# A change to a kernel

A Trainium2 kernel in Tile. Each change is traced through the code before it is run; then its result is given, and at the end why.

## The inputs

From the reference program:

~~~python
D_MODEL = 1024
BATCH = 1
SEQ = 512
DEPTH = 2
DEC_BATCH = 8
DEC_SEQ = 1
PAST_LEN = 2048
PAGE_SIZE = 128
N_A_LAYERS = DEPTH // 2
N_B_LAYERS = DEPTH - N_A_LAYERS
POOL_WINDOWS = (2, 4, 8, 16)
N_POOL_GROUPS = len(POOL_WINDOWS)
POOL_GROUP = D_MODEL // N_POOL_GROUPS
POOL_BUF = max(POOL_WINDOWS) - 1
HEAD_DIM = 64
N_HEADS = D_MODEL // HEAD_DIM
N_KV_HEADS = 4
GROUP = N_HEADS // N_KV_HEADS
KV_DIM = N_KV_HEADS * HEAD_DIM
WINDOW = 128
BLOCK = WINDOW
ROT_DIM = HEAD_DIM // 4
ROPE_THETA = 500000.0
D_FF = 2816
EPS = 1e-5
kernel_name = 'yoco_pool_swa_sink_macaron_step'
_drawn_inputs = setup_inputs
def setup_inputs(seed: int = 0) -> dict:
    key = jax.random.key(seed)
    ks = jax.random.split(key, 20)
    f32 = jnp.float32
    wb = min(WINDOW, PAST_LEN)
    nrm = lambda k, s, sc: jax.random.normal(k, s, f32) * sc
    return {
        'x_prompt': nrm(ks[0], (BATCH, SEQ, D_MODEL), 1.0),
        'x_sample': nrm(ks[1], (DEC_BATCH, DEC_SEQ, D_MODEL), 1.0),
        'state_pool': nrm(ks[2], (N_A_LAYERS, DEC_BATCH, POOL_BUF, D_MODEL), 1.0),
        'cache_k_win': nrm(ks[3], (DEC_BATCH, wb, N_KV_HEADS, HEAD_DIM), 1.0),
        'cache_v_win': nrm(ks[4], (DEC_BATCH, wb, N_KV_HEADS, HEAD_DIM), 1.0),
        'norm_g': 1.0 + nrm(ks[5], (DEPTH, 3, D_MODEL), 0.05),
        'ffn_w_gate': nrm(ks[6], (DEPTH, 2, D_MODEL, D_FF), D_MODEL ** -0.5),
        'ffn_w_up': nrm(ks[7], (DEPTH, 2, D_MODEL, D_FF), D_MODEL ** -0.5),
        'ffn_w_down': nrm(ks[8], (DEPTH, 2, D_FF, D_MODEL), D_FF ** -0.5),
        'pool_w': nrm(ks[9], (N_A_LAYERS, N_POOL_GROUPS, POOL_GROUP, POOL_GROUP), POOL_GROUP ** -0.5),
        'pool_scale': 1.0 + nrm(ks[10], (N_A_LAYERS, D_MODEL), 0.1),
        'kv_norm_g': 1.0 + nrm(ks[11], (D_MODEL,), 0.05),
        'w_kv': nrm(ks[12], (D_MODEL, 2 * KV_DIM), D_MODEL ** -0.5),
        'w_q': nrm(ks[13], (N_B_LAYERS, D_MODEL, N_HEADS * HEAD_DIM), D_MODEL ** -0.5),
        'w_o': nrm(ks[14], (N_B_LAYERS, N_HEADS * HEAD_DIM, D_MODEL), (N_HEADS * HEAD_DIM) ** -0.5),
        'attn_sinks': nrm(ks[15], (N_B_LAYERS, N_HEADS), 0.5),
        'final_norm_g': 1.0 + nrm(ks[16], (D_MODEL,), 0.05),
    }
def setup_inputs(seed=0):
    import zlib
    import numpy as np
    out = dict(_drawn_inputs(seed))
    spreads = {}
    factors = {'attn_sinks': 8.0}
    for name, (base, spread) in spreads.items():
        noise = np.random.default_rng([zlib.crc32(name.encode()), seed]).standard_normal(out[name].shape)
        drawn = base * np.exp(spread * noise) if base else spread * noise
        out[name] = __import__('jax').numpy.asarray(drawn.astype(out[name].dtype))
    for name, factor in factors.items():
        out[name] = (out[name] * factor).astype(out[name].dtype)
    return out
~~~

## The kernel

This version passes the check below. Parts that the changes do not touch are left out, as marked.

~~~python
import math
from contextlib import ExitStack
import numpy as np
import concourse.bass as bass
import concourse.tile as tile
from concourse import mybir
from concourse.masks import make_identity
from concourse._compat import with_exitstack
F32 = mybir.dt.float32
F32R = mybir.dt.float32r
I32 = mybir.dt.int32
AF = mybir.ActivationFunctionType
ALU = mybir.AluOpType
AX = mybir.AxisListType
P = 128
D = 1024
KT = 8
FF = 2816
SP = 512
NS = 8
TOK = SP + NS
TW = TOK + NS
H = TOK // 2
PARTS = (8, 8, 6)
LAG = 2
VLAG = 3
NH = 3
NPL = (4, 3, 2, 3)
HD = 64
NB = SP // P
WINS = (2, 4, 8, 16)
EPS = 1e-5
PAST = 2048
NEG = -1.0e30
C_MASK = 0
C_COS = C_MASK + 512
C_SIN = C_COS + TOK
C_SEL = C_SIN + TOK
C_AB = C_SEL + 32
C_END = C_AB + 2
B_G = 0
B_S = 512
B_T = 520
B_W = 776
def shape_constants():
    c = np.zeros((P, C_END), np.float32)
    q = np.arange(P)[:, None]
# ... lines 48 to 71 left out
    for gi, w in enumerate(WINS):
# ... lines 73 to 76 left out
        for b in range(NS):
            band[112 + b, gi, B_S + b] = 1.0 / w - 1.0
            band[120 + b, gi, B_S + b] = 1.0 / w
    return c, band
def rows(raw):
    return raw.rearrange("p k c -> p (k c)").rearrange("p (r k c) -> p r k c", r=2, k=KT)
class Weights:
    def __init__(self, nc, rawp, splp, chunks_ahead, ahead):
        self.nc, self.rawp, self.splp = nc, rawp, splp
        self.ca, self.ahead = chunks_ahead, ahead
        self.chunks, self.items = [], []
        self.nl = self.na = self.ns = self.ng = 0
        self.late = None
        self.pin = lambda ins: ins
    def chunk(self, *dmas):
        self.chunks.append([list(dmas), None, None])
        return len(self.chunks) - 1
    def piece(self, ch, view):
        self.items.append([ch, view, None])
    def last(self):
        if self.late is not None:
            self.piece(*self.late)
            self.late = None
    def load(self, i):
        while self.nl <= min(i, len(self.chunks) - 1):
            self.begin(len(self.chunks[self.nl][0]))
            self.nl += 1
    def begin(self, n):
        c = self.chunks[self.nl]
        if c[1] is None:
            c[1] = self.rawp.tile([P, KT, 256], F32, tag="raw", name=f"raw{self.nl}")
        for f in c[0][:n]:
            f(c[1])
        c[0] = c[0][n:]
    def add_up(self, i):
        while self.na <= min(i, len(self.chunks) - 1):
            c = self.chunks[self.na]
            if c[2]:
                c[2](c[1])
            self.na += 1
    def sums(self, ch, again):
        G, V, tmp = self.nc.gpsimd, self.nc.vector, {}
        def blk(raw, r, c):
            return rows(raw)[:, r - 1, 4 * c - 4 : 4 * c, :]
        def loaded(raw):
            s1 = self.splp.tile([P, 4, P], F32, tag="S", name="S", bufs=4)
            tmp[1] = s1
            again(s1)
            G.dma_start(s1, blk(raw, 2, 2), accum_op=ALU.add)
            G.dma_start(blk(raw, 2, 1), blk(raw, 1, 1), accum_op=ALU.add)
        self.chunks[ch][2] = loaded
        def s2(raw):
            V.tensor_tensor(blk(raw, 1, 1), blk(raw, 1, 1), tmp[1], op=ALU.add)
            return blk(raw, 1, 1)
        def s4(raw):
            V.tensor_tensor(blk(raw, 1, 2), blk(raw, 1, 2), blk(raw, 1, 1), op=ALU.add)
            return blk(raw, 1, 2)
        self.piece(ch, lambda raw: blk(raw, 1, 1))
        self.piece(ch, lambda raw: tmp[1])
        self.last()
        self.piece(ch, s2)
        self.piece(ch, lambda raw: blk(raw, 1, 2))
        self.piece(ch, s4)
        self.piece(ch, lambda raw: blk(raw, 2, 1))
        self.late = (ch, lambda raw: blk(raw, 2, 2))
    def _split(self, i):
        nc = self.nc
        while self.ns <= min(i, len(self.items) - 1):
            it = self.items[self.ns]
            self.load(it[0])
            self.add_up(it[0])
            src = it[1](self.chunks[it[0]][1])
            n = src.shape[1]
            wh = self.splp.tile([P, 4, P], F32R, tag="wh", name="wh")
            wl = self.splp.tile([P, 4, P], F32R, tag="wl", name="wl")
            dh, dl = wh[:, :n, :], wl[:, :n, :]
            if len(src.shape) == 4:
                dh = dh.rearrange("p k (e d) -> p k e d", e=2)
                dl = dl.rearrange("p k (e d) -> p k e d", e=2)
            self.pin(nc.scalar.activation(dh, src, AF.Copy))
            self.pin(nc.vector.tensor_tensor(dl, src, dh.bitcast(F32), op=ALU.subtract))
            it[2] = (wh, wl)
            held = any(c < it[0] for c, _, _ in self.items[self.ns + 1 : self.ns + 3])
            self.load(it[0] + self.ca - held)
            self.add_up(it[0] + 1)
            self.ns += 1
    def get(self):
        self._split(self.ng)
        w = self.items[self.ng][2]
        self.ng += 1
        return w
    def prefetch(self):
        self._split(self.ng - 1 + self.ahead)
@with_exitstack
def yoco_step(ctx, tc, ins, outs):
    nc = tc.nc
    (x_prompt, x_sample, state_pool, cache_k, cache_v, norm_g, w_gate, w_up, w_down, pool_w, pool_scale,
     kv_norm_g, w_kv, w_q, w_o, attn_sinks, final_norm_g, consts, bands) = ins
    y_prompt, y_sample, pool_prompt, pool_sample, k_win_p, v_win_p, k_win_s, v_win_s = outs
    V, S, T = nc.vector, nc.scalar, nc.tensor
    cp = ctx.enter_context(tc.tile_pool(name="cp", bufs=1))
    big = ctx.enter_context(tc.tile_pool(name="big", bufs=8))
    rawp = ctx.enter_context(tc.tile_pool(name="rawp", bufs=3))
    splp = ctx.enter_context(tc.tile_pool(name="splp", bufs=6))
    psp = ctx.enter_context(tc.tile_pool(name="psp", bufs=4, space=bass.MemoryType.PSUM))
    cnt = [0]
    def duo():
        cnt[0] += 1
        return psp.tile([P, 2, 512], F32, tag="ps", name=f"ps{cnt[0]}")
    def ps():
        return duo()[:, 0, :]
    def pair(tags, shape, dtype=F32R):
        return tuple(big.tile(shape, dtype, tag=t, name=t) for t in tags)
    XX, TT, HH = ("xh", "xl"), ("th", "tl"), ("hh", "hl")
    def split(dst, src, scale=None):
        hi, lo = dst
        if scale is None:
            S.activation(hi, src, AF.Copy)
            V.tensor_tensor(lo, src, hi.bitcast(F32), op=ALU.subtract)
        else:
            S.activation(hi, src, AF.Copy, scale=scale)
            V.scalar_tensor_tensor(lo, src, scale, hi.bitcast(F32), op0=ALU.mult, op1=ALU.subtract)
    def later(ins):
        return tc.keep_in_program_order(ins)
    W = Weights(nc, rawp, splp, 2, 5)
    def ld(dst, src):
        return lambda raw: later(nc.sync.dma_start(dst(raw), src))
    def plain(ch, kt, col):
        n = (kt + 1) // 2
        for k0, k1 in ((0, n), (n, kt)):
            W.piece(ch, lambda raw, k0=k0, k1=k1: raw[:, k0:k1, col : col + P])
            W.last()
    def plan_ffn(l, f):
        g3 = w_gate[l, f].rearrange("(k p) c -> p k c", p=P)
        u3 = w_up[l, f].rearrange("(k p) c -> p k c", p=P)
        d3 = w_down[l, f].rearrange("(k p) c -> p k c", p=P)
        t0 = 0
        for n in PARTS:
            for j in range(t0, t0 + n):
                c = slice(j * P, (j + 1) * P)
                cuts = ((0, 4), (4, 8)) if (l, f, j) == (0, 0, 0) else ((0, 8),)
                ch = W.chunk(
                    *[
                        ld(lambda raw, k=k, o=o: rows(raw)[:, o, k[0] : k[1], :], w3[:, k[0] : k[1], c])
                        for k in cuts
                        for o, w3 in ((0, g3), (1, u3))
                    ]
                )
                if j < NPL[2 * l + f]:
                    for k0 in (0, 4):
                        for o in (0, 1):
                            W.piece(ch, lambda raw, k0=k0, o=o: rows(raw)[:, o, k0 : k0 + 4, :])
                else:
                    W.sums(ch, ld(lambda t: t, u3[:, :4, c]))
            for c in range(4):
                ch = W.chunk(ld(lambda raw, n=n: raw[:, :n, :], d3[:, t0 : t0 + n, c * 256 : (c + 1) * 256]))
                plain(ch, n, 0)
                plain(ch, n, P)
            t0 += n
    plan_ffn(0, 0)
    plan_ffn(0, 1)
    kv3 = w_kv.rearrange("(k p) c -> p k c", p=P)
    for c in range(2):
        ch = W.chunk(ld(lambda raw: raw, kv3[:, :, c * 256 : (c + 1) * 256]))
        for k0 in (0, 4):
            for col in (0, P):
                W.piece(ch, lambda raw, k0=k0, col=col: raw[:, k0 : k0 + 4, col : col + P])
    plan_ffn(1, 0)
    wq5 = w_q[0].rearrange("(k p) (g e i d) -> p k g e i d", p=P, g=2, e=2, i=4)
    for t in range(0, 8, 2):
        gp, i = t // 4, t % 4
        ch = W.chunk(
            *[
                ld(
                    lambda raw, e=e: raw.rearrange("p k (e i d) -> p k e i d", e=2, i=2)[:, :, e],
                    wq5[:, :, gp, e, i : i + 2, :],
# ... lines 253 to 256 left out
        for j in range(2):
            for k0 in (0, 4):
                W.piece(
                    ch,
                    lambda raw, j=j, k0=k0: raw.rearrange("p k (e i d) -> p k e i d", e=2, i=2)[:, k0 : k0 + 4, :, j, :],
                )
    wo5 = w_o[0].rearrange("(g e i d) c -> e d g i c", g=2, e=2, i=4)
    for g in range(2):
        for c in range(2):
            half = lambda raw: raw.rearrange("p k c -> p (k c)").rearrange("p (k c) -> p k c", k=4)
            ch = W.chunk(
                *[
                    ld(
                        lambda raw, e=e: half(raw)[e * 64 : (e + 1) * 64],
                        wo5[e, :, g, :, c * 512 : (c + 1) * 512],
# ... lines 272 to 275 left out
            for m in range(4):
                W.piece(ch, lambda raw, m=m: half(raw)[:, :, m * P : (m + 1) * P])
    plan_ffn(1, 1)
    ident = cp.tile([P, P], F32, name="ident")
    make_identity(nc, ident)
    ones = cp.tile([P, P], F32, name="ones")
    V.memset(ones, 1.0)
    acc = cp.tile([P, TW], F32, name="acc")
    V.memset(acc[:, TOK:], 0.0)
    x = [cp.tile([P, TOK], F32, name=f"x{k}") for k in range(KT)]
    gT = cp.tile([P, 72], F32, name="gT")
    def gcol(n, k):
        return gT[:, n * 8 + k : n * 8 + k + 1]
    N_KV, N_FIN, N_PS = 6, 7, 8
    r_tok = cp.tile([P, 8], F32, name="r_tok")
    R = cp.tile([P, TOK], F32, name="R")
    def hcols(t, hf):
        return t[:, hf * H : (hf + 1) * H]
    def halves(t):
        return t.rearrange("p (h c) -> p h c", h=2)
    def square(k, pool, tag, order=lambda ins: ins):
        sq = pool.tile([P, TOK], F32, tag=tag, name="sq", bufs=1 if tag == "rp0" else 2)
        S.activation(sq, x[k], AF.Square)
        if k == 0:
            order(V.tensor_copy(acc[:, :TOK], sq))
        else:
            order(V.tensor_tensor(acc[:, :TOK], acc[:, :TOK], sq, op=ALU.add))
    pss_ = [None]
    nsb = [4]
    def rstd_tok(t0=0, t1=5):
        pss_[0] = duo()
        pss = pss_[0][:, 0, :]
        for t in range(t0, t1):
            lo = t * P if t < 4 else 400
            T.matmul(pss[:, t : t + 1], acc[:, lo : lo + P], ones[:, 0:1], start=True, stop=True)
        v, y, t_ = (cp.tile([P, 5], F32, tag=n, name=n)[:, t0:t1] for n in ("nv", "ny", "nt"))
# ... lines 312 to 314 left out
        for it in range(3):
            V.tensor_tensor(t_, y, y, op=ALU.mult)
            V.scalar_tensor_tensor(t_, t_, -0.5, v, op0=ALU.mult, op1=ALU.mult)
            o = r_tok[:, t0:t1] if it == 2 else y
            V.scalar_tensor_tensor(o, t_, 1.5, y, op0=ALU.add, op1=ALU.mult)
    def rstd_samples():
        pr2 = pss_[0][:, 0, 8 : 8 + NS]
        T.matmul(pr2, r_tok[:, 4:5].broadcast_to([P, P]), ident[:, 112:120], start=True, stop=True)
        S.copy(R[:, SP:], pr2)
    def rstd_all():
        pr, pr2 = pss_[0][:, 1, :], pss_[0][:, 0, 8 : 8 + NS]
        for t in range(4):
            T.matmul(
                pr[:, t * P : (t + 1) * P], r_tok[:, t : t + 1].broadcast_to([P, P]), ident, start=True, stop=True
            )
        T.matmul(pr2, r_tok[:, 4:5].broadcast_to([P, P]), ident[:, 112:120], start=True, stop=True)
        S.copy(R[:, :SP], pr)
        S.copy(R[:, SP:], pr2)
    def terms(w, xx):
        return ((w[0], xx[0]), (w[0], xx[1]), (w[1], xx[0]))
    def mm(w, kk, mov, banks, first, last, halves=(0, 1), pin=lambda ins: ins):
        for i, (a, b) in enumerate(terms(w, mov)):
            for hf in halves:
                ins = T.matmul(
                    banks[:, hf, :H],
                    a[:, kk, :],
                    hcols(b, hf),
                    start=(first and i == 0),
                    stop=(last and i == 2),
                )
                pin(ins)
    def mm_tile(mov, banks, prefetch=True):
        nk = len(mov)
        n = (nk + 1) // 2
        for k0, k1 in ((0, n), (n, nk)):
            w = W.get()
            if prefetch:
                W.prefetch()
            for k in range(k0, k1):
                mm(w, k - k0, mov[k], banks, k == 0, k == nk - 1)
    def product(mov, bank, more=False):
        w = W.get()
        W.prefetch()
        for kk in range(4):
            for i, (a, b) in enumerate(terms(w, mov[kk])):
                T.matmul(
                    bank[:, :H],
                    a[:, kk, :],
                    b,
                    start=(not more and kk == 0 and i == 0),
                    stop=(kk == 3 and i == 2),
                    skip_group_check=more,
                )
    def hidden(g, hs):
        hp = pair(hs.tags, [P, TOK])
        split(hp, g)
        hs.append(hp)
    class Hidden(list):
        def __init__(self, tags):
            self.tags = tags
    copied, there = [], [False]
    def known():
        there[0] = True
        while copied:
            copied.pop(0)()
    def plain_tile(tmp, mov, hs, hooks):
        pg, pu = duo(), duo()
        for k0 in (0, 4):
            for banks in (pg, pu):
                w = W.get()
                W.prefetch()
                for k in range(k0, k0 + 4):
                    mm(w, k - k0, mov[k], banks, k == 0, k == KT - 1)
                if hooks:
                    hooks.pop(0)()
        plain_end(tmp, pg, pu, hs)
    def plain_end(tmp, pg, pu, hs):
        g = tmp.tile([P, TOK], F32, tag="g", name="g")
        t = tmp.tile([P, TOK], F32, tag="t", name="t")
        if not there[0]:
            S.copy(halves(g), pg[:, :, :H])
            S.copy(halves(t), pu[:, :, :H])
            def rest():
                V.tensor_tensor(g, g, R, op=ALU.mult)
                S.activation(g, g, AF.Silu)
                V.scalar_tensor_tensor(g, t, -1.0, g, op0=ALU.mult, op1=ALU.mult)
                hidden(g, hs)
            copied.append(rest)
        else:
            V.tensor_tensor(halves(g), pg[:, :, :H], halves(R), op=ALU.mult)
            S.activation(t, g, AF.Silu)
# ... lines 406 to 408 left out
    def finish():
        if unfinished:
            unfinished.pop()()
    def strassen_tile(tmp, xx, tt, hs):
        B = lambda src, ks, hf: [tuple(hcols(z, hf) for z in src[k]) for k in ks]
        lo, up = range(4), range(4, 8)
        g = tmp.tile([P, TOK], F32, tag="g", name="g")
        t = tmp.tile([P, TOK], F32, tag="t", name="t")
        sa = tmp.tile([P, TOK], F32, tag="sa", name="sa")
        sb = tmp.tile([P, H], F32, tag="sb", name="sb", bufs=nsb[0])
# ... lines 419 to 433 left out
        def rest():
            V.tensor_tensor(hcols(g, 1), sb, hcols(t, 1), op=ALU.mult)
            product(B(tt, up, 1), a, True)
            V.tensor_tensor(hcols(g, 0), a[:, :H], hcols(t, 0), op=ALU.mult)
            hidden(g, hs)
        unfinished.append(rest)
    def sums(tmp, n, tt):
        for k in range(4):
            xa = tmp.tile([P, TOK], F32, tag="sa", name="xa")
            xb = tmp.tile([P, TOK], F32, tag="sa", name="xb")
            for kk, xn in ((k, xa), (k + 4, xb)):
                S.activation(xn, x[kk], AF.Copy, scale=gcol(n, kk))
            t12 = tmp.tile([P, TOK], F32, tag="sb", name="t12", bufs=nsb[0])
            t34 = tmp.tile([P, TOK], F32, tag="sb", name="t34", bufs=nsb[0])
            b11, b12, b21, b22 = hcols(xa, 0), hcols(xa, 1), hcols(xb, 0), hcols(xb, 1)
            t1, t2, t3, t4 = hcols(t12, 0), hcols(t12, 1), hcols(t34, 0), hcols(t34, 1)
            later(V.tensor_tensor(t1, b11, b12, op=ALU.subtract))
            V.scalar_tensor_tensor(t2, t1, -1.0, b22, op0=ALU.mult, op1=ALU.subtract)
            tt[k] = pair(TT, [P, TOK])
            split(tt[k], t12)
            yield
            later(V.tensor_tensor(t3, b22, b12, op=ALU.subtract))
            V.scalar_tensor_tensor(t4, t2, -1.0, b21, op0=ALU.mult, op1=ALU.subtract)
            tt[k + 4] = pair(TT, [P, TOK])
            split(tt[k + 4], t34)
            yield
    def ffn(fi, tmp, mov, hooks, tt, tags, after, before_last=None, first=None, by_halves=None):
        j = 0
        for pi, n in enumerate(PARTS):
            last = pi == len(PARTS) - 1
            hs = Hidden(tags)
            for _ in range(n):
                if j == 0 and first is not None:
                    plain_end(tmp, *first, hs)
                elif j < NPL[fi]:
                    plain_tile(tmp, mov, hs, hooks)
                else:
                    while hooks:
                        hooks.pop(0)()
                    strassen_tile(tmp, mov, tt, hs)
                j += 1
            nk = (n + 1) // 2
            rest = NH if last and by_halves is not None else 0
            def add(m, bank, hfs):
                c = slice(hfs[0] * H, (hfs[-1] + 1) * H)
                u = tmp.tile([P, TOK], F32, tag="sb", name="u", bufs=nsb[0])[:, c]
                parts = lambda z: z.rearrange("p (h c) -> p h c", c=H)
                V.tensor_tensor(parts(u), bank[:, hfs[0] : hfs[-1] + 1, :H], parts(R[:, c]), op=ALU.mult)
                V.scalar_tensor_tensor(x[m][:, c], u, -0.5, x[m][:, c], op0=ALU.mult, op1=ALU.add)
            banks = {m: duo() for m in (0, 1)}
            late = []
            for m in (0, 1):
                for k0, k1 in ((0, nk), (nk, n)):
                    w = W.get()
                    for k in range(k0, min(k1, n - 1)):
                        mm(w, k - k0, hs[k], banks[m], k == 0, False)
                    finish()
                late.append((w, m))
            for w, m in late:
                mm(w, n - 1 - nk, hs[n - 1], banks[m], False, True)
            W.prefetch()
            for m in range(KT - rest):
                if m > 1:
                    banks[m] = duo()
                    mm_tile(hs, banks[m])
                add(m, banks[m], (0, 1))
                if last:
                    if before_last is not None:
                        next(before_last, None)
                    after(m)
            ws = {}
            for hf in range(2 if rest else 0):
                for m in range(KT - rest, KT):
                    if not hf:
                        banks[m] = duo()
                        ws[m] = W.get(), W.get()
                    for k in range(n):
                        mm(ws[m][k // nk], k % nk, hs[k], banks[m], k == 0, k == n - 1, (hf,))
                    add(m, banks[m], (hf,))
                    by_halves(m, hf)
    def ff_pool():
        return tc.tile_pool(name="ff", bufs=2)
    def deferred(n, tmp, tag, tags, lst, w=TOK):
        def f(k):
            z = pair(tags, [P, w])
            split(tuple(a[:, :TOK] for a in z), x[k], gcol(n, k))
            lst.append(z)
            square(k, tmp, tag)
        return f
    def start_hooks(tmp, n, tt, late):
        steps = sums(tmp, n, tt)
        step = lambda: next(steps, None)
        there[0] = False
        none = lambda: None
        def norm():
            rstd_tok()
            step()
        def norm_all():
            rstd_all()
            known()
        return [none] * late + [norm, none, norm_all] + [step] * 7
    mov1 = []
    with ff_pool() as tmp:
        xv = x_prompt[0].rearrange("(b p) c -> p b c", p=P)
        xt = {}
        def load_x(eng, c, b2):
            xt[c, b2] = big.tile([P, 2, 256], F32, tag=TT[b2], name="xt")
            later(eng.dma_start(xt[c, b2], xv[:, 2 * b2 : 2 * b2 + 2, c * 256 : (c + 1) * 256]))
        grow = tmp.tile([48, P], F32, tag="g", name="grow")
        grow2 = tmp.tile([24, P], F32, tag="g", name="grow2")
        later(nc.scalar.dma_start(grow, norm_g.rearrange("l n (k p) -> (l n k) p", p=P)))
        xs = [big.tile([NS, 512], F32, tag=t, name="xs") for t in HH]
        for i in range(2):
            later(nc.scalar.dma_start(xs[i], x_sample[:, 0, i * 512 : (i + 1) * 512]))
        for b2 in range(2):
            load_x(nc.sync, 0, b2)
        W.begin(2)
        warm = cp.tile([P, 1], F32, name="warm")
        later(S.activation(warm, ones[:, 0:1], AF.Square))
        for b2 in range(2):
            load_x(nc.scalar, 1, b2)
        for b2 in range(2):
            load_x(nc.sync, 2, b2)
        W.load(0)
        for b2 in range(2):
            load_x(nc.sync, 3, b2)
        W.load(2)
        nc.gpsimd.dma_start(grow2[0:8, :], kv_norm_g.rearrange("(k p) -> k p", p=P))
        nc.gpsimd.dma_start(grow2[8:16, :], final_norm_g.rearrange("(k p) -> k p", p=P))
        nc.gpsimd.dma_start(grow2[16:24, :], pool_scale.rearrange("l (k p) -> (l k) p", p=P))
        sinks = cp.tile([P, 64], F32, name="sinks")
        nsinks = cp.tile([P, 64], F32, name="nsinks")
        sink_s = cp.tile([P, 2], F32, name="sink_s")
        sraw = cp.tile([P, 16], F32, name="sraw")
        mov0, tt = [], {}
        pd = duo()
        for i in range(7):
            later(T.matmul(pd[:, 1, :P], ones, ones, start=True, stop=True))
        later(T.transpose(pd[:, 0, :48], grow, ident[:48, :48]))
        later(S.copy(gT[:, :48], pd[:, 0, :48]))
        def x_tile(k):
            pd = duo()
            for b in range(NB):
                src = xt[k // 2, b // 2][:, b % 2, (k % 2) * P : (k % 2 + 1) * P]
                later(T.transpose(pd[:, 0, b * P : (b + 1) * P], src, ident))
            src = xs[k // 4][:, (k % 4) * P : (k % 4 + 1) * P]
            later(T.transpose(pd[:, 1, :NS], src, ident[:NS, :NS]))
            px = pd.rearrange("p b c -> p (b c)")[:, :TOK]
            xh, xl = pair(XX, [P, TOK])
            later(S.activation(xh, px, AF.Copy, scale=gcol(0, k)))
            later(V.scalar_tensor_tensor(xl, px, gcol(0, k), xh.bitcast(F32), op0=ALU.mult, op1=ALU.subtract))
            mov0.append((xh, xl))
            def copy():
                if k % 2:
                    later(S.copy(x[k], px))
                else:
                    later(V.tensor_copy(x[k], px))
            return copy
        W.pin = later
        first = duo(), duo()
        copies = [x_tile(0)]
        ws = [W.get()]
        copies.append(x_tile(1))
        ws.append(W.get())
        for k in range(KT):
            if k == 3:
                ws = [ws[0], ws[1], W.get(), W.get()]
            for o, banks in enumerate(first):
                mm(ws[k // 4 * 2 + o], k % 4, mov0[k], banks, k == 0, k == KT - 1, pin=later)
                if not o:
                    copies.pop(0)()
                    if k + 2 < KT:
                        copies.append(x_tile(k + 2))
            if k > 4:
                W.prefetch()
        W.pin = lambda ins: ins
        for k in range(KT):
            square(k, tmp, "g")
        pd = duo()
        T.transpose(pd[:, 0, 48:72], grow2, ident[:24, :24])
        S.copy(gT[:, 48:], pd[:, 0, 48:72])
        prep = {}
        sel = cp.tile([P, 34], F32, name="sel")
        sts = cp.tile([P, KT, NS], F32, name="sts")
        def pool_prep():
            wp3 = pool_w[0].rearrange("g (k p) c -> p (g k) c", p=P)
            def raw(shape, src):
                r = splp.tile(shape, F32, tag="S", name="pr", bufs=4)
                nc.scalar.dma_start(r, src)
                return r
            st = [raw([120, 512], state_pool[0, :, :, i * 512 : (i + 1) * 512].rearrange("b r c -> (b r) c")) for i in (0, 1)]
            nc.scalar.dma_start(sel, consts[:, C_SEL : C_SEL + 34])
            pst = ps()
# ... lines 627 to 637 left out
            for i in range(4):
                raws.append(raw([P, 2, 256], wp3[:, 2 * i : 2 * i + 2, :]))
            for i in range(4):
                prep["w", i] = pair(TT, [P, 2, 256])
                split(prep["w", i], raws[i])
                raws.append(raw([P, 512], bands[:, i, :512]))
                yield
            for i in range(4):
                G = big.tile([P, B_T], F32R, tag="th", name="G")
                S.activation(G[:, :512], raws[4 + i], AF.Copy)
                prep["G", i] = G
                raws.append(raw([P, B_W - 512], bands[:, i, 512:]))
            yield
            for i in range(4):
                S.activation(prep["G", i][:, 512:], raws[8 + i][:, : B_T - 512], AF.Copy)
                bt = big.tile([P, 2, 256], F32R, tag="tl", name="bt")
# ... lines 654 to 657 left out
        after = deferred(1, tmp, "g", XX, mov1, TW)
        ffn(0, tmp, mov0, start_hooks(tmp, 0, tt, 2), tt, HH, after, pool_prep(), first)
    with tc.tile_pool(name="pm", bufs=2) as pm:
        for k in range(KT):
            split(tuple(z[:, TOK:TW] for z in mov1[k]), sts[:, k, :])
        tok0 = (0, 128, 256, 384, 400)
        r5 = pm.tile([P, 1], F32, name="r5", bufs=1)
        def zt(gi):
            pd = duo()
            banks = [pd[:, 0, :], pd[:, 1, :], ps()]
            wh, wl = prep["w", gi]
            views = []
            for tau in range(5):
                o = banks[tau // 2][:, (tau % 2) * 256 : (tau % 2) * 256 + 256]
                views.append(o)
                n = 0
                for kk in range(2):
                    xh, xl = mov1[2 * gi + kk]
                    s = slice(tok0[tau], tok0[tau] + P)
                    for a, b in ((xh, wh), (xh, wl), (xl, wh)):
                        T.matmul(o, a[:, s], b[:, kk, :], start=(n == 0), stop=(n == 5))
                        n += 1
            return views
        def zt_evac(views):
            zh = pm.tile([P, 5, 256], F32R, tag="zh", name="zh")
            zl = pm.tile([P, 5, 256], F32R, tag="zl", name="zl")
            for tau in range(5):
                split((zh[:, tau, :], zl[:, tau, :]), views[tau], r_tok[:, tau : tau + 1] if tau < 4 else r5)
            return zh, zl
        def band(gi, zz):
            zh, zl = zz
            Gt, (th, tl) = prep["G", gi], (prep["T", gi][:, 0, :], prep["T", gi][:, 1, :])
            G = lambda c: Gt[:, B_G + c : B_G + c + 256]
            for mi in range(2):
# ... lines 692 to 697 left out
                for half, lst in ((0, pl), (1, pr)):
                    for i, (tau, z, b) in enumerate(lst):
                        T.matmul(
# ... lines 701 to 703 left out
                            start=(i == 0),
                            stop=(i == len(lst) - 1),
                        )
                bs = Gt[:, B_S : B_S + NS]
# ... lines 708 to 716 left out
                split(z, x[m], gcol(2, m))
                mov2.append(z)
        mov2 = []
        hx = pm.tile([P, KT, P], F32, name="hx", bufs=1)
# ... lines 721 to 738 left out
        for a in range(2):
# ... lines 740 to 742 left out
            hrow = splp.tile([120, 512], F32, tag="S", name="hrow", bufs=4)
# ... lines 744 to 748 left out
    with ff_pool() as tmp:
        later(nc.sync.dma_start(pool_sample[0, :, 0:14, :], state_pool[0, :, 1:15, :]))
        for dst, src in ((k_win_s, cache_k), (v_win_s, cache_v)):
            later(
                nc.sync.dma_start(
                    dst[:, 0:127].rearrange("b s g d -> b s (g d)"), src[:, 1:128].rearrange("b s g d -> b s (g d)")
                )
            )
        later(nc.sync.dma_start(sraw, attn_sinks.broadcast_to([P, 16])))
        for b in range(NS):
            later(nc.sync.dma_start(sink_s[b * 16 : (b + 1) * 16, 0:1], attn_sinks.rearrange("l h -> h l")))
        tt = {}
        ffn(1, tmp, mov2, start_hooks(tmp, 2, tt, 2), tt, HH, deferred(N_KV, tmp, "g", XX, movk))
    kvs = ExitStack()
    kvp = kvs.enter_context(tc.tile_pool(name="kvp", bufs=1))
    kT = [kvp.tile([P, TOK], F32, tag="kT", name=f"kT{g}", bufs=2) for g in range(2)]
    vtok = kvp.tile([P, NB, 256], F32, name="vtok")
    knew = kvp.tile([NS, 256], F32, name="knew")
    vnew = kvp.tile([NS, 256], F32, name="vnew")
    swap = [i + 8 if i < 8 else i - 8 if i < 16 else i for i in range(32)]
    def rope(out, banks, cosr, sinr, pool, tags):
        n = 1 if tags[0] == "rp0" else 2
        raw = pool.tile([P, TOK], F32, tag=tags[0], name="rp0", bufs=n)
        sw = pool.tile([P, TOK], F32, tag=tags[1], name="rp1", bufs=n)
        S.copy(halves(raw), banks[:, :, :H])
        V.tensor_tensor(out, raw, cosr, op=ALU.mult)
        V.stream_shuffle(sw, raw, swap)
        V.tensor_tensor(sw, sw, sinr, op=ALU.mult)
        V.tensor_tensor(out, out, sw, op=ALU.add)
    mov4 = []
    nsb[0] = 3
    with ff_pool() as tmp:
# ... lines 781 to 787 left out
        cs = rawp.tile([P, 2, TOK], F32, tag="raw", name="cs")
        nc.scalar.dma_start(cs.rearrange("p a t -> p (a t)"), consts[:, C_COS : C_COS + 2 * TOK])
        def kv_pass(after):
            banks = [duo() for _ in range(2)]
            for k0 in (0, 4):
                ws = [W.get(), W.get()]
                W.prefetch()
                for k in range(k0, k0 + 4):
                    for w, bk in zip(ws, banks):
                        mm(w, k - k0, movk[k], bk, k == 0, k == KT - 1)
                    after(k)
            return banks
        def during_k(k):
            if k == 1:
                rstd_tok()
            if k == 3:
                rstd_all()
        mov3, tt = [], {}
        steps = sums(tmp, 3, tt)
        def during_v(k):
            mov3.append(pair(HH, [P, TOK]))
            split(mov3[k], x[k], gcol(3, k))
            if k >= 4:
                next(steps)
# ... lines 812 to 817 left out
        vT = [tmp.tile([P, TOK], F32, tag="g", name="vT") for g in range(2)]
        for g in range(2):
            V.tensor_tensor(halves(vT[g]), vb[g][:, :, :H], halves(R), op=ALU.mult)
        def outputs():
            win = tmp.tile([P, 256], F32, tag="t", name="win")
# ... lines 823 to 829 left out
            nc.gpsimd.dma_start(k_win_s[:, 127].rearrange("b g d -> b (g d)"), knew)
            for b2 in range(2):
                pv = ps()
                for b in (2 * b2, 2 * b2 + 1):
                    for g in range(2):
                        o = (b % 2) * 256 + g * P
                        T.transpose(pv[:, o : o + P], vT[g][:, b * P : (b + 1) * P], ident)
                S.copy(vtok[:, 2 * b2 : 2 * b2 + 2, :], pv.rearrange("p (b c) -> p b c", b=2))
            nc.gpsimd.dma_start(v_win_p[0].rearrange("s g d -> s (g d)"), vtok[:, 3, :])
            pvs = ps()
# ... lines 840 to 844 left out
        def attention_prep():
            for i in range(4):
                kc.append(splp.tile([P, 2, 256], F32, tag="S", name="kc", bufs=4))
                later(nc.sync.dma_start(kc[i], cache_k[2 * i : 2 * i + 2].rearrange("b s g d -> s b (g d)")))
                nc.gpsimd.dma_start(kc[i][0:1], knew[2 * i : 2 * i + 2, :])
            yield
            for i in range(4):
                z = pair(("tl", "tl"), [P, SP])
                if i < 2:
                    kk.append(z)
                    split(z, kT[i][:, :SP])
                else:
                    vv.append(tuple(a.rearrange("p (b c) -> p b c", b=2) for a in z))
                    split(vv[-1], vtok[:, 2 * i - 4 : 2 * i - 2, :])
                if i:
# ... lines 860 to 867 left out
        hooks = [step, outputs] + [step] * 4
        ffn(2, tmp, mov3, hooks, tt, XX, deferred(4, tmp, "g", HH, mov4), attention_prep())
    nsb[0] = 4
    mov5, mov6 = [], []
    with tc.tile_pool(name="at", bufs=2) as at:
        cst = at.tile([P, 512], F32, name="cst", bufs=1)
        nc.scalar.dma_start(cst, consts[:, C_MASK : C_MASK + 512])
        csq = rawp.tile([P, 2, TOK], F32, tag="raw", name="csq")
        nc.scalar.dma_start(csq.rearrange("p a t -> p (a t)"), consts[:, C_COS : C_COS + 2 * TOK])
        cosq, sinq = csq[:, 0, :], csq[:, 1, :]
        qz = [at.tile([P, 2, 4, NS], F32, name=f"qz{g}", bufs=1) for g in range(2)]
        for g in range(2):
            nc.gpsimd.memset(qz[g], 0.0)
        r8 = at.tile([P, NB], F32, name="r8", bufs=1)
        nr8 = at.tile([P, NB, 2], F32, name="nr8", bufs=1)
        oS = at.tile([P, KT, NS], F32, name="oS", bufs=1)
        oT = [big.tile([P, SP], F32, tag="th", name="oT") for t in range(KT)]
        def q_half(banks, k0):
            w = W.get()
            W.prefetch()
            for k in range(k0, k0 + 4):
                mm(w, k - k0, mov4[k], banks, k == 0, k == KT - 1)
        def q_evac(t, banks):
            qT = at.tile([P, TOK], F32, tag="qT", name="qT", bufs=1)
            rope(qT, banks, cosq, sinq, at, ("rp0", "rp1"))
            qq = pair(XX, [P, SP])
            split(qq, qT[:, :SP])
            for e in range(2):
                rows = slice(e * 64, e * 64 + 64)
                V.tensor_copy(qz[t // 4][rows, e, t % 4, :], qT[rows, SP:])
            return qq
        class Unit:
            def __init__(self, t, h):
                self.t, self.h = t, h
                self.bs = (2 * h, 2 * h + 1)
# ... lines 903 to 917 left out
            def softmax(self):
                c0 = self.t * 8 + self.h * 4
                mx, nm, es, den = (at.tile([P, 4], F32, tag=n, name=n) for n in ("mx", "nm", "es", "den"))
                self.sms = []
                for bi, b in enumerate(self.bs):
                    if (2 * self.t + self.h) % 3 < 2:
                        sm = at.tile([P, 512], F32, tag="sm", name="sm", bufs=4)
                    else:
                        sm = kvp.tile([P, TOK], F32, tag="kT", name="sm", bufs=2)
# ... lines 927 to 1008 left out
        def q_part(t, h):
            if h == 0:
                qb[t] = duo()
            q_half(qb[t], 4 * h)
# ... lines 1013 to 1022 left out
        rs8 = at.tile([P, NS], F32, name="rs8", bufs=1)
# ... lines 1024 to 1030 left out
        prT = at.tile([P, P], F32, name="prT", bufs=1)
        sT = at.tile([P, P], F32, name="sT", bufs=1)
# ... lines 1033 to 1046 left out
        def sample_softmax():
            pd = ps()
            T.transpose(pd[:, :P], sT, ident)
            smx = at.tile([P, 4], F32, name="smx", bufs=1)
            pr = at.tile([P, P], F32, name="pr", bufs=1)
# ... lines 1052 to 1059 left out
        def sample_turn(pr):
            pk = ps()
            T.transpose(pk[:, :P], pr, ident)
            V.tensor_copy(prT, pk[:, :P])
# ... lines 1064 to 1080 left out
        def o_split():
            t = len(mov5)
            z = pair(HH, [P, TOK])
            split(tuple(a[:, :SP] for a in z), oT[t])
            mov5.append(z)
        def o_samples(t):
            split(tuple(a[:, SP:TOK] for a in mov5[t]), oS[:, t, :])
        parts = {}
        def o_part(m, k0, halves_=(0, 1), after=None):
            if m not in parts:
                parts[m] = duo(), W.get()
                W.prefetch()
            bank, w = parts[m]
            for k in range(k0, k0 + 4):
                mm(w, k - k0, mov5[k], bank, k == k0, k == k0 + 3, halves_)
            if halves_[-1] == 1:
                V.tensor_tensor(halves(x[m]), bank[:, :, :H], halves(x[m]), op=ALU.add)
                del parts[m]
                if after is not None:
                    after(m)
        pr_s, vc = [], []
        def load_values():
            vc.append(rawp.tile([P, NS, 256], F32, tag="raw", name="vc"))
            later(nc.sync.dma_start(vc[0], cache_v.rearrange("b s g d -> s b (g d)")))
            nc.gpsimd.dma_start(vc[0][0:1], vnew)
# ... lines 1106 to 1149 left out
    with ff_pool() as tmp:
        tt = {}
        yt = [tmp.tile([P, 4, 512], F32, name="yt", bufs=1)]
        ys = []
        xgs, waiting = {}, []
        def turn(k, t0=0, t1=5):
# ... lines 1156 to 1161 left out
            if k == 4 and len(yt) < 2:
                yt.append(rawp.tile([P, 4, 512], F32, tag="raw", name="yt1"))
            if t1 > 4 and k % 4 == 0:
                ys.append(big.tile([P, 512], F32, tag=XX[k // 4], name="ys"))
# ... lines 1166 to 1172 left out
        def scaled(k, c):
            if k not in xgs:
                xgs[k] = tmp.tile([P, TOK], F32, tag=("t", "sa")[k % 2], name="xg")
            S.activation(xgs[k][:, c], x[k][:, c], AF.Copy, scale=gcol(N_FIN, k))
        def final_after(k):
            square(k, tmp, "g")
            scaled(k, slice(0, TOK))
            waiting.append(k)
            if len(waiting) > 2:
                turn(waiting.pop(0))
        def store(tiles):
# ... lines 1184 to 1197 left out
        def final_half(k, hf):
            c = slice(hf * H, (hf + 1) * H)
            sq = tmp.tile([P, TOK], F32, tag="g", name="sq")
            S.activation(sq[:, c], x[k][:, c], AF.Square)
            V.tensor_tensor(acc[:, c], acc[:, c], sq[:, c], op=ALU.add)
            scaled(k, c)
            if not hf and waiting:
                turn(waiting.pop(0))
            if (k, hf) > (KT - NH, 0) and not hf:
# ... lines 1207 to 1214 left out
        ffn(3, tmp, mov6, start_hooks(tmp, 5, tt, 1), tt, HH, final_after, by_halves=final_half)
# ... lines 1216 to 1218 left out
_INS = ['x_prompt', 'x_sample', 'state_pool', 'cache_k_win', 'cache_v_win', 'norm_g', 'ffn_w_gate', 'ffn_w_up',
        'ffn_w_down', 'pool_w', 'pool_scale', 'kv_norm_g', 'w_kv', 'w_q', 'w_o', 'attn_sinks', 'final_norm_g']
_OUTS = [((1, 512, 1024), 'float32'), ((8, 1, 1024), 'float32'), ((1, 1, 15, 1024), 'float32'),
         ((1, 8, 15, 1024), 'float32'), ((1, 128, 4, 64), 'float32'), ((1, 128, 4, 64), 'float32'),
         ((8, 128, 4, 64), 'float32'), ((8, 128, 4, 64), 'float32')]
def kernel(**inputs):
# ... lines 1225 to 1232 left out
    for name, a in given.items():
        arrays[f"in_{name}_dram"] = a
        args.append(nc.dram_tensor(f"in_{name}_dram", a.shape, mybir.dt.from_np(a.dtype), kind="ExternalInput").ap())
    outs = []
    for i, (shape, dtype) in enumerate(_OUTS):
        dt = mybir.dt.from_np(np.dtype(dtype))
        outs.append(nc.dram_tensor(f"out_{i}_dram", shape, dt, kind="ExternalOutput").ap())
# ... lines 1240 to 1244 left out
~~~

## The check

Each version is built for the chip and then run in the instruction-level simulator with its race detector on. The run must end, and the outputs must be finite and agree with the reference within bounds. A version can fail by a data race, a semaphore race, a deadlock, NaN or inf, wrong values, a read of memory that it has not written, or a refusal by the build. The simulator fills memory that was never written with NaN and refuses most reads of bytes that still belong to an earlier tile. Tile gives a tile its slot at its first write; tiles of one tag take their slots in the order in which the code first writes them, while other ready work may be reordered; a deadlock over slots is found when the kernel is built.

## Change 1, to the kernel above

~~~diff
--- before.py
+++ after.py
@@ -26,6 +26,7 @@
 VLAG = 3
 NH = 3
 NPL = (4, 3, 2, 3)
+FIRST = ((0, 2), (2, 4), (4, 8))
 HD = 64
 NB = SP // P
 WINS = (2, 4, 8, 16)
@@ -199,8 +200,8 @@
     def later(ins):
         return tc.keep_in_program_order(ins)
     W = Weights(nc, rawp, splp, 2, 5)
-    def ld(dst, src):
-        return lambda raw: later(nc.sync.dma_start(dst(raw), src))
+    def ld(dst, src, eng=nc.sync):
+        return lambda raw: later(eng.dma_start(dst(raw), src))
     def plain(ch, kt, col):
         n = (kt + 1) // 2
         for k0, k1 in ((0, n), (n, kt)):
@@ -214,18 +215,22 @@
         for n in PARTS:
             for j in range(t0, t0 + n):
                 c = slice(j * P, (j + 1) * P)
-                cuts = ((0, 4), (4, 8)) if (l, f, j) == (0, 0, 0) else ((0, 8),)
+                cuts = FIRST if (l, f, j) == (0, 0, 0) else ((0, 8),)
                 ch = W.chunk(
                     *[
-                        ld(lambda raw, k=k, o=o: rows(raw)[:, o, k[0] : k[1], :], w3[:, k[0] : k[1], c])
+                        ld(
+                            lambda raw, k=k, o=o: rows(raw)[:, o, k[0] : k[1], :],
+                            w3[:, k[0] : k[1], c],
+                            nc.scalar if len(cuts) > 1 and o == 0 and k[1] <= 4 else nc.sync,
+                        )
                         for k in cuts
                         for o, w3 in ((0, g3), (1, u3))
                     ]
                 )
                 if j < NPL[2 * l + f]:
-                    for k0 in (0, 4):
+                    for k0, k1 in cuts if len(cuts) > 1 else ((0, 4), (4, 8)):
                         for o in (0, 1):
-                            W.piece(ch, lambda raw, k0=k0, o=o: rows(raw)[:, o, k0 : k0 + 4, :])
+                            W.piece(ch, lambda raw, k0=k0, k1=k1, o=o: rows(raw)[:, o, k0:k1, :])
                 else:
                     W.sums(ch, ld(lambda t: t, u3[:, :4, c]))
             for c in range(4):
@@ -536,27 +541,30 @@
     with ff_pool() as tmp:
         xv = x_prompt[0].rearrange("(b p) c -> p b c", p=P)
         xt = {}
-        def load_x(eng, c, b2):
+        def load_x(c, b2):
             xt[c, b2] = big.tile([P, 2, 256], F32, tag=TT[b2], name="xt")
-            later(eng.dma_start(xt[c, b2], xv[:, 2 * b2 : 2 * b2 + 2, c * 256 : (c + 1) * 256]))
+            later(nc.sync.dma_start(xt[c, b2], xv[:, 2 * b2 : 2 * b2 + 2, c * 256 : (c + 1) * 256]))
+        def load_x1(k):
+            xt[0, k] = big.tile([P, NB, P], F32, tag=TT[k], name="xt")
+            later(nc.sync.dma_start(xt[0, k], xv[:, :, k * P : (k + 1) * P]))
         grow = tmp.tile([48, P], F32, tag="g", name="grow")
         grow2 = tmp.tile([24, P], F32, tag="g", name="grow2")
+        xs = [big.tile([NS, 512], F32, tag=t, name="xs") for t in HH]
+        warm = cp.tile([P, 1], F32, name="warm")
+        load_x1(0)
         later(nc.scalar.dma_start(grow, norm_g.rearrange("l n (k p) -> (l n k) p", p=P)))
-        xs = [big.tile([NS, 512], F32, tag=t, name="xs") for t in HH]
-        for i in range(2):
-            later(nc.scalar.dma_start(xs[i], x_sample[:, 0, i * 512 : (i + 1) * 512]))
-        for b2 in range(2):
-            load_x(nc.sync, 0, b2)
         W.begin(2)
-        warm = cp.tile([P, 1], F32, name="warm")
+        later(nc.scalar.dma_start(xs[0], x_sample[:, 0, :512]))
+        load_x1(1)
+        W.begin(2)
+        later(nc.scalar.dma_start(xs[1], x_sample[:, 0, 512:]))
         later(S.activation(warm, ones[:, 0:1], AF.Square))
         for b2 in range(2):
-            load_x(nc.scalar, 1, b2)
-        for b2 in range(2):
-            load_x(nc.sync, 2, b2)
+            load_x(1, b2)
         W.load(0)
-        for b2 in range(2):
-            load_x(nc.sync, 3, b2)
+        for c in (2, 3):
+            for b2 in range(2):
+                load_x(c, b2)
         W.load(2)
         nc.gpsimd.dma_start(grow2[0:8, :], kv_norm_g.rearrange("(k p) -> k p", p=P))
         nc.gpsimd.dma_start(grow2[8:16, :], final_norm_g.rearrange("(k p) -> k p", p=P))
@@ -567,14 +575,17 @@
         sraw = cp.tile([P, 16], F32, name="sraw")
         mov0, tt = [], {}
         pd = duo()
-        for i in range(7):
+        for i in range(9):
             later(T.matmul(pd[:, 1, :P], ones, ones, start=True, stop=True))
         later(T.transpose(pd[:, 0, :48], grow, ident[:48, :48]))
         later(S.copy(gT[:, :48], pd[:, 0, :48]))
         def x_tile(k):
             pd = duo()
             for b in range(NB):
-                src = xt[k // 2, b // 2][:, b % 2, (k % 2) * P : (k % 2 + 1) * P]
+                if k < 2:
+                    src = xt[0, k][:, b, :]
+                else:
+                    src = xt[k // 2, b // 2][:, b % 2, (k % 2) * P : (k % 2 + 1) * P]
                 later(T.transpose(pd[:, 0, b * P : (b + 1) * P], src, ident))
             src = xs[k // 4][:, (k % 4) * P : (k % 4 + 1) * P]
             later(T.transpose(pd[:, 1, :NS], src, ident[:NS, :NS]))
@@ -591,20 +602,27 @@
             return copy
         W.pin = later
         first = duo(), duo()
+        ws = {}
+        def weights(i):
+            k0, k1 = FIRST[i]
+            two = [(W.get(), k0) for o in range(2)]
+            for k in range(k0, k1):
+                ws[k] = two
+        ws_g = (W.get(), 0)
         copies = [x_tile(0)]
-        ws = [W.get()]
+        ws[0] = ws[1] = [ws_g, (W.get(), 0)]
         copies.append(x_tile(1))
-        ws.append(W.get())
         for k in range(KT):
-            if k == 3:
-                ws = [ws[0], ws[1], W.get(), W.get()]
+            if k in (1, 3):
+                weights((k + 1) // 2)
             for o, banks in enumerate(first):
-                mm(ws[k // 4 * 2 + o], k % 4, mov0[k], banks, k == 0, k == KT - 1, pin=later)
+                w, k0 = ws[k][o]
+                mm(w, k - k0, mov0[k], banks, k == 0, k == KT - 1, pin=later)
                 if not o:
                     copies.pop(0)()
                     if k + 2 < KT:
                         copies.append(x_tile(k + 2))
-            if k > 4:
+            if k > 3:
                 W.prefetch()
         W.pin = lambda ins: ins
         for k in range(KT):
~~~

### Trace

1. The diff, hunk by hunk.
 - `FIRST = ((0, 2), (2, 4), (4, 8))` is a new constant.
 - `ld` gains an `eng` argument, default `nc.sync`.
 - `plan_ffn` cuts chunk 0 into six DMAs, with the gate parts of k 0..1 and 2..3 on `nc.scalar`, and into six pieces instead of four.
 - `load_x` loses its engine argument. `load_x1` writes `xt[0, k]` as [P, 4, 128] under tags "th" and "tl".
 - Start-up DMAs are reordered, with two `W.begin(2)` calls before `W.load(0)`.
 - The warm-up matmuls go from 7 to 9, into `pd[:, 1, :P]`.
 - `x_tile` reads `xt[0, k][:, b, :]` for k < 2.
 - The first matmul loop takes its weights by `ws[k][o]`, calls `weights` at k = 1 and 3, and prefetches for `k > 3` instead of `k > 4`. This touches tags "wh" and "wl", 6 slots each.

2. Does each DMA of chunk 0 get the right engine and slice? The engine and `w3[...]` are arguments of `ld`, evaluated inside the comprehension, and the destination lambda binds `k=k, o=o`. The list is g01, u01, g23, u23, g47, u47. The first `begin(2)` takes g01 and u01 and allocates the raw tile, since `c[1] is None`. The second takes g23 and u23, with `c[0] = c[0][n:]`. `load(0)` calls `begin(2)` for the last pair and sets `nl` to 1, then `load(2)` brings it to 3. All eight k-blocks of both halves are written, each once, by DMAs that may start from either HWDGE queue. The regions are disjoint, and each is traced for the split that reads it.

3. Are the pieces well shaped? Pieces 0..3 give `src` as [P, 2, 128], so n = 2 and `dh = wh[:, :2, :]`. Pieces 4 and 5 give n = 4. The matmul at k = 0 reads `a[:, 0, :]`, k = 1 reads index 1, k = 2 with k0 = 2 reads index 0, k = 3 reads index 1, and k = 7 with k0 = 4 reads index 3. No unwritten part of a two-block tile is read.

4. Does `ws` name the right items? `ws_g` takes item 0, and the next `W.get()` item 1, so `ws[0] = ws[1]`. At k = 1, `(1 + 1) // 2` = 1 and `weights(1)` gets items 2 and 3 for k 2..3. At k = 3, index 2 gets items 4 and 5 for k 4..7. `ng` is then 6. Gate and up alternate as `o` does. The numbering is right.

5. Are the x loads right? `xv[:, :, k * P : (k + 1) * P]` is [P, 4, 128], and `[:, b, :]` is block b of column tile k, the same data as before. For c = 1, 2, 3 the old form stays, and `xt[1, ...]` serves k = 2, 3. Each of "th" and "tl" gets four x tiles among its eight slots. The [P, 2, 256] and [P, 4, 128] forms are both 2048 bytes per partition, so space does not change. `xs` is declared before its two DMAs, and `warm` before its activation.

6. Do nine warm-up matmuls matter? Each writes bank 1 of `pd` with start and stop, on one engine, and nothing reads that bank. The transpose goes to bank 0. This closes.

7. Which slots do the weight splits hold? `splp` has `bufs=6`, so from item 6 on, an item of "wh" needs a slot freed by one of the items before it. Items 0..5 fill all six slots by k = 3, with no wait.

8. What does the earlier prefetch ask for? At k = 4, `prefetch` runs `self._split(self.ng - 1 + self.ahead)` with ng = 6 and ahead = 5, which is `_split(10)`. Items 6, 7, 8, 9, 10 are split there. Items 6..9 are the four pieces of chunk 1 (j = 1 < NPL[0] = 4), and item 10 is the first piece of chunk 2. Items 6 and 7 follow items 0 and 1, last read at k = 1. Items 8 and 9 follow items 2 and 3, last read at k = 3. Those readers are already issued and need only operands made before them.

9. And item 10? It needs the slot of one of items 4..9. Items 6..9 are not read in this loop at all; their readers come in a later tile. Items 4 and 5 are the gate and up weights of k 4..7. The earliest release is therefore that of item 4, after `mm(w, 3, mov0[7], ...)` at k = 7, o = 0.

10. Can the k = 7 matmuls run while item 10 waits? `mov0[7]` is made by `x_tile(7)`. The call is `copies.append(x_tile(k + 2))`, at k = 5, after the prefetch at the end of k = 4. Its `xh` is `later(S.activation(xh, px, ...))` on ScalarE. Item 10's `self.pin(nc.scalar.activation(dh, src, AF.Copy))` is also on ScalarE, and `W.pin = later` still holds until the loop ends. `later` is `tc.keep_in_program_order`, so item 10's activation stays ahead of `xh` of tile 7. The Trainium skill describes ScalarE's queue as strict FIFO.

11. The chain closes on itself: item 10's activation waits for item 4's release; that release waits for the k = 7 matmul; that matmul waits for `xh` of tile 7; and that activation stands behind item 10's activation in the kept order. The DVE half has the same shape: item 10's `wl` subtraction is pinned ahead of `xl` of tile 7.

12. Does the old count have the same cycle, which would refute the reading? There ng = 4 and the first prefetch came at k = 5: `_split(8)`. Item 8 needed item 2's slot, whose last reader was also the k = 7 matmul. But `x_tile(7)` was called inside k = 5 before that prefetch, so `xh` of tile 7 was ahead of item 8's activation. Its PSUM slot, that of tile 5, was released by the `copy` popped just before. Only `copy` calls for x[6] and x[7] came after, and no k = 7 matmul needs them. The old order has no cycle; moving the call one trip earlier creates it.

13. Does the raw tag add anything? Item 6 calls `load(3)`, which takes chunk 0's slot; chunk 0's last split is item 5, already issued. Item 10 calls `load(4)`, taking chunk 1's slot after item 9. Neither is a cycle.

14. Weighing: slices, item numbers, x loads and engine choice all hold. The prefetch at k = 4 requires a seventh live slot before the input of the matmul that frees one has been issued on the same pinned engines. This depends on no timing, so the forecast is a deadlock over the "wh" slots, found when the kernel is built.

Verdict before the run: it deadlocks (chance of passing: 4 in 100).

### Result

The version deadlocked.

~~~text
DeadlockException: Deadlock detected!
Tile ps11_344 (needed by I-345, InstMatmult from kernel.py::589) is waiting for a slot of tag 'ps' of pool 'psp' (bufs=4); all of that tag's slots are held by ps10_295, ps2_150, ps3_151, ps9_272.
Tile wh_330 (needed by I-332, InstActivation from kernel.py::157) is waiting for a slot of tag 'wh' (without tag= or offset=, a tile's tag is its name) of pool 'splp' (bufs=6); all of that tag's slots are held by wh_257, wh_261, wh_311, wh_318, wh_322, wh_326.
Tile xa_690 (needed by I-692, InstActivation from kernel.py::450) is waiting for a slot of tag 'sa' of pool 'ff' (bufs=2); all of that tag's slots are held by xa_526, xb_527.
Tile raw5_542 (needed by I-543, InstDMACopy from kernel.py::204) is waiting for a slot of tag 'raw' of pool 'rawp' (bufs=3); all of that tag's slots are held by raw2_128, raw3_315, raw4_334.
If the tiles on a line above must be live at the same time, raise bufs= for their tag or give some of them another tag.
  line 1258, in kernel: with _tile.TileContext(nc, schedule_with_timeline_sim=True) as tc:
~~~

## Trying a fix

Steps 8 to 11 found it: `wh_330` is item 10, blocked by items 4 and 5 (`wh_257`, `wh_261`) and 6 to 9 (`wh_311` to `wh_326`). `ps11_344`, tile 7, also needs `ps9_272`, whose pinned ScalarE copy stands behind item 10. The faulty line is `if k > 3:`.

~~~diff
--- before.py
+++ after.py
@@ -623,5 +623,5 @@
                     if k + 2 < KT:
                         copies.append(x_tile(k + 2))
-            if k > 3:
+            if k > 4:
                 W.prefetch()
         W.pin = lambda ins: ins
~~~

At k = 5 the copy of x[5] and `x_tile(7)` precede `_split(10)`, so the k = 6 and 7 matmuls have every operand ahead of item 10 in the pinned order. Item 4 then frees its slot. Later prefetches ask for item i + 5 after the readers of item i - 1, as before. Tile sizes do not change. What remains is a fault in the reordered loads that the build stopped before showing; none appears in the printed code. Chance of passing: 93 in 100.

The patched version passed the check.

The run confirms that with `if k > 4:` the build finds an order and the outputs pass; the patched version was not run on a chip. The patch cures the fault and gives up only the prefetch at k = 4, though by the slot count items 6 to 9 could have stayed there; that form was not run. The forecast's general claim on later prefetches is too wide: in `kv_pass`, `ws = [W.get(), W.get()]` and `W.prefetch()` precede the readers of both items, but those splits are not pinned.

## Why change 1 failed

The rule comes from the code: under `W.pin = later`, a split that waits for a slot must not be written ahead of anything pinned that the slot-freeing matmul needs on the same engine. Before the change the first prefetch came at k = 5, when `copies.pop(0)()` had written the copy of x[5] and `x_tile(7)` had been called. The split that waited for the k = 7 matmul therefore stood behind all of that matmul's inputs.

On a chip. The build stops while the instructions are being ordered, so no program exists and nothing reaches a chip.

The trace in hindsight. The forecast was right, and by the real cause. Steps 8 to 11 decided it and hold. Steps 10 and 11 close the cycle through `xh` of tile 7; the message shows the block one link earlier, at that tile's transposes, which lack a "ps" slot because the pinned copy of x[5] is also behind item 10. Step 12 names that copy only as what protected the old order. Its recount holds, and the patched version bears it out: `_split(10)` at k = 5 passes. Step 13's doubt about "raw" closes as it said, since raw3 and raw4 got their slots. No step rested on left-out lines.

To carry over. When a change adds pieces or moves a prefetch under a program-order pin, count the highest item it splits against the tag's slots, and check that everything the slot-freeing matmul needs on the engines of the pinned split, PSUM-releasing copies included, is written before that split.
